# A change to a kernel

A Trainium2 kernel in Tile. Each change is traced through the code before it is run; then its result is given, and at the end why.

## The inputs

From the reference program:

~~~python
D_MODEL = 1024
BATCH = 1
SEQ = 1024
DEPTH = 1
DEC_BATCH = 1
DEC_SEQ = 64
PAST_LEN = 512
CHUNK = 64
Q_BLOCK = 128
GLA_HEADS = 4
GLA_DK = D_MODEL // 2 // GLA_HEADS
GLA_DV = D_MODEL // GLA_HEADS
GLA_QK = GLA_HEADS * GLA_DK
GLA_V = GLA_HEADS * GLA_DV
GLA_GATE_RANK = 16
GLA_GATE_TEMP = 16.0
SB_HEADS = 8
SB_DH = D_MODEL // SB_HEADS
SB_W = SB_HEADS * SB_DH
D_FF = 2816
LN_EPS = 1e-5
DN_ALPHA = (2 * DEPTH) ** 0.25
DN_BETA = (8 * DEPTH) ** -0.25
SPLITS = (GLA_QK, GLA_QK, GLA_V, GLA_V, GLA_GATE_RANK, SB_W, SB_W, SB_W, D_MODEL, D_MODEL)
D_IN = sum(SPLITS)
SPLIT_POINTS = tuple(int(v) for v in np.cumsum(SPLITS)[:-1])
kernel_name = 'gla_stickbreaking_macaron_deepnorm_stream'
_drawn_inputs = setup_inputs
def setup_inputs(seed: int = 0) -> dict:
    key = jax.random.key(seed)
    ks = iter(jax.random.split(key, 32))
    def nrm(shape, scale):
        return jax.random.normal(next(ks), shape, jnp.float32) * scale
    L = DEPTH
    return {
        'x_prompt': nrm((BATCH, SEQ, D_MODEL), 1.0),
        'x_sample': nrm((DEC_BATCH, DEC_SEQ, D_MODEL), 1.0),
        'state_gla': nrm((L, DEC_BATCH, GLA_HEADS, GLA_DK, GLA_DV), 1.0),
        'cache_sb_k': nrm((L, DEC_BATCH, PAST_LEN, SB_HEADS, SB_DH), 1.0),
        'cache_sb_v': nrm((L, DEC_BATCH, PAST_LEN, SB_HEADS, SB_DH), 1.0),
        'ffn1_w_in': nrm((L, D_MODEL, 2 * D_FF), D_MODEL ** -0.5),
        'ffn1_w_out': nrm((L, D_FF, D_MODEL), D_FF ** -0.5 * DN_BETA),
        'ln1_g': 1.0 + nrm((L, D_MODEL), 0.02),
        'ln1_b': nrm((L, D_MODEL), 0.02),
        'w_in': nrm((L, D_MODEL, D_IN), D_MODEL ** -0.5),
        'w_gla_gate_up': nrm((L, GLA_GATE_RANK, GLA_QK), GLA_GATE_RANK ** -0.5),
        'b_gla_gate': nrm((L, GLA_QK), 0.1),
        'g_gla_norm': 1.0 + nrm((L, GLA_HEADS, GLA_DV), 0.02),
        'w_gla_o': nrm((L, GLA_V, D_MODEL), GLA_V ** -0.5),
        'w_sb_o': nrm((L, SB_W, D_MODEL), SB_W ** -0.5),
        'w_out': nrm((L, D_MODEL, D_MODEL), D_MODEL ** -0.5 * DN_BETA),
        'ln2_g': 1.0 + nrm((L, D_MODEL), 0.02),
        'ln2_b': nrm((L, D_MODEL), 0.02),
        'ffn2_w_in': nrm((L, D_MODEL, 2 * D_FF), D_MODEL ** -0.5),
        'ffn2_w_out': nrm((L, D_FF, D_MODEL), D_FF ** -0.5 * DN_BETA),
        'ln3_g': 1.0 + nrm((L, D_MODEL), 0.02),
        'ln3_b': nrm((L, D_MODEL), 0.02),
    }
def setup_inputs(seed=0):
    import zlib
    import numpy as np
    out = dict(_drawn_inputs(seed))
    spreads = {}
    factors = {'cache_sb_k': 98.4,
     'g_gla_norm': 70.292,
     'ln2_g': 2.814,
     'ln2_b': 2.841,
     'ln3_g': 25.734,
     'ln3_b': 23.91,
     'cache_sb_v': 6.162}
    for name, (base, spread) in spreads.items():
        noise = np.random.default_rng([zlib.crc32(name.encode()), seed]).standard_normal(out[name].shape)
        drawn = base * np.exp(spread * noise) if base else spread * noise
        out[name] = __import__('jax').numpy.asarray(drawn.astype(out[name].dtype))
    for name, factor in factors.items():
        out[name] = (out[name] * factor).astype(out[name].dtype)
    return out
~~~

## The kernel

This version passes the check below. Parts that the changes do not touch are left out, as marked.

~~~python
from contextlib import ExitStack
from itertools import chain
import numpy as np
import concourse.bacc as bacc
import concourse.bass as bass
import concourse.tile as tile
from concourse import mybir
from concourse._compat import with_exitstack
from concourse.bass_utils import run_bass_kernel_spmd
from concourse.masks import make_identity
F32 = mybir.dt.float32
F32R = mybir.dt.float32r
U8 = mybir.dt.uint8
AF = mybir.ActivationFunctionType
ALU = mybir.AluOpType
PSUM = bass.MemoryType.PSUM
DRAM = bass.MemoryType.DRAM
P = 128
D = 1024
KT = D // P
TP = 1024
TS = 64
T = TP + TS
PAST = 512
DFF = 2816
NH = DFF // P
ALPHA = 2.0 ** 0.25
# ... lines 28 to 33 stand in the diff
SBH = 8
C_GQ, C_GK, C_GV, C_GR, C_LR = 0, 512, 1024, 2048, 3072
C_SQ, C_SK, C_SV, C_GA, C_GB = 3088, 4112, 5136, 6160, 7184
QSCALE = 128.0 ** -0.5
INV_TEMP = 1.0 / 16.0
V_LN1G, V_LN1B, V_LN2G, V_LN2B, V_LN3G, V_LN3B, V_BG, V_GN = 0, 8, 16, 24, 32, 40, 48, 52
NV = 60
def f32(ap):
    return ap.bitcast(F32)
def weave(main, filler):
    due = 0.0
    for want in main:
        due += want
        while due > 0:
            got = next(filler, None)
            if got is None:
                due = 0.0
                break
            due -= got
def drain(gen, us=None):
    for got in gen:
        if us is not None:
            us -= got
            if us <= 0:
                return
def alternate(*gens):
    gens = list(gens)
    while gens:
        for g in list(gens):
            want = next(g, None)
            if want is None:
                gens.remove(g)
            else:
                yield want
def cost(n, w):
    return n * w / 2400.0
@with_exitstack
def tile_encoder_layer(
    ctx: ExitStack,
    tc: tile.TileContext,
    x, state, cache_k, cache_v, vecs, lnrows,
    f1_in, f1_out, w_in, w_up, w_ao, w_bo, w_o, f2_in, f2_out,
    y_out, k_out, v_out, gla_p, gla_s,
# ... lines 77 to 96 stand in the diff
    nc.gpsimd.memset(ones, 1.0 / D)
# ... lines 98 to 119 stand in the diff
        nc.sync.dma_start(out=wup[:16, :], in_=w_up)
        nc.sync.dma_start(out=wup[16:, :], in_=w_up)
        wlr = wp.tile([P, 1024], F32, name="raw", tag="raw", bufs=3)
        wlr = wlr[:, : KT * 16].rearrange("p (k m) -> p k m", m=16)
        nc.sync.dma_start(
            out=wlr, in_=w_in[:, C_LR : C_LR + 16].rearrange("(k p) m -> p k m", p=P)
        )
        nc.scalar.copy(wlr2[:, :, :16], wlr)
# ... lines 128 to 134 stand in the diff
        )
        nc.vector.tensor_copy(causal, mf)
        for a in atts:
            nc.vector.memset(a, 0.0)
    def wraw(src, r0, c0):
        raw = wp.tile([P, 1024], F32, name="raw", tag="raw", bufs=3)
        rv = raw.rearrange("p (k m) -> p k m", m=256)
        nc.sync.dma_start(
            out=rv,
            in_=src[r0 : r0 + 512, c0 : c0 + 256].rearrange("(k p) m -> p k m", p=P),
        )
        return rv
    def wslot():
        wh = wp.tile([P, 1024], F32R, name="wh", tag="wh", bufs=4)
        wl = wp.tile([P, 1024], F32R, name="wl", tag="wl", bufs=4)
        return wh, wl
    def wsplit(oh, ol, src):
        nc.scalar.copy(oh, src)
        nc.gpsimd.tensor_tensor(ol, src, f32(oh), op=ALU.subtract)
    def wpair(src, c0):
        raws = [wraw(src, 0, c0), wraw(src, 512, c0)]
        out = []
        for j in range(2):
            wh, wl = wslot()
            wh = wh.rearrange("p (k m) -> p k m", m=P)
            wl = wl.rearrange("p (k m) -> p k m", m=P)
            for h in range(2):
                ks = slice(4 * h, 4 * h + 4)
# ... lines 163 to 165 left out
    def wtile(src, c0):
        raw = wp.tile([P, 1024], F32, name="raw", tag="raw", bufs=3)
        rv = raw.rearrange("p (k m) -> p k m", m=P)
        nc.sync.dma_start(out=rv, in_=src[:, c0 : c0 + P].rearrange("(k p) m -> p k m", p=P))
        wh, wl = wslot()
        wh = wh.rearrange("p (k m) -> p k m", m=P)
        wl = wl.rearrange("p (k m) -> p k m", m=P)
        for ks in (slice(0, 4), slice(4, 8)):
            wsplit(wh[:, ks, :], wl[:, ks, :], rv[:, ks, :])
        return wh, wl
    def whalves(src, c0, r0s=(0, 512)):
        out = []
        for r0 in r0s:
            rv = wraw(src, r0, c0)
            wh, wl = wslot()
            wh = wh.rearrange("p (k m) -> p k m", m=256)
            wl = wl.rearrange("p (k m) -> p k m", m=256)
            wsplit(wh, wl, rv)
            out.append((wh, wl))
        return out
    def aslot(name, w):
        th = ap.tile([P, KT, 384], F32R, name=name + "h", tag=name + "h")
        tl = ap.tile([P, KT, 384], F32R, name=name + "l", tag=name + "l")
        return th[:, :, :w], tl[:, :, :w]
    def mm3(ps, wts, act, w):
        wh, wl = wts
        xh, xl = act
        for k in range(KT):
# ... lines 194 to 201 stand in the diff
                nc.tensor.matmul(ps[:, :w], ones, t, start=(i == 0), stop=(i == len(parts) - 1))
            return ps[:, :w]
        s, sp = tmp(w, "s"), tmp(w, "s")
        nc.vector.tensor_add(s, acc[:, 0, :], acc[:, 1, :])
        for m in range(2, 5):
            nc.vector.tensor_add(s, s, acc[:, m, :])
        nc.gpsimd.tensor_tensor(sp, acc[:, 5, :], acc[:, 6, :], op=ALU.add)
        nc.gpsimd.tensor_tensor(sp, sp, acc[:, 7, :], op=ALU.add)
        nc.vector.tensor_add(s, s, sp)
        yield waits[0]
        mean = stat([s])
        parts = []
        for m in range(KT):
            nc.vector.tensor_tensor(acc[:, m, :], acc[:, m, :], mean, op=ALU.subtract)
            sq = tmp(w, "s" if m in (0, 5) else "sq")
            nc.scalar.activation(sq, acc[:, m, :], AF.Square)
            if m in (0, 5):
                parts.append(sq)
            elif m < 5:
                nc.vector.tensor_add(parts[0], parts[0], sq)
            else:
                nc.gpsimd.tensor_tensor(parts[1], parts[1], sq, op=ALU.add)
        yield waits[1]
        nc.vector.tensor_add(parts[0], parts[0], parts[1])
        var = stat(parts[:1])
        rstd = tmp(w, "r")
        nc.scalar.activation(rstd, var, AF.Sqrt, bias=eps)
        nc.vector.reciprocal(rstd, rstd)
        for m in range(KT):
            nc.vector.scalar_tensor_tensor(
                acc[:, m, :], acc[:, m, :], vec(gi + m), rstd, op0=ALU.mult, op1=ALU.mult
            )
            nc.scalar.activation(acc[:, m, :], acc[:, m, :], AF.Identity, bias=vec(bi + m))
            emit(m)
    def norm_split(c, acc, gi, bi, out, waits, after=None):
        slots = []
        def emit(m):
            if not slots:
                slots.append(out())
            oh, ol = slots[0]
# ... lines 242 to 248 stand in the diff
                emit(m)
    def ffn(X, acc, w_i, w_u, hp, pf, staged):
        hid = {}
        def gate_up(wg, wu, j, cs):
            for c in cs:
                w = CHUNKS[c][1]
                psg = mmps()
                mm3(psg, wg, X[c], w)
                yield cost(24, w)
                psu = pf.tile([P, 512], F32, name="up", tag="up", bufs=4)
                mm3(psu, wu, X[c], w)
                sg = tmp(w, "sg")
                nc.scalar.activation(sg, psg[:, :w], AF.Silu)
                nc.vector.scalar_tensor_tensor(
                    sg, sg, 0.5, psu[:, :w], op0=ALU.mult, op1=ALU.mult
                )
                hh = hp.tile([P, w], F32R, name="hh", tag=f"hh{c}", bufs=5)
                hl = hp.tile([P, w], F32R, name="hl", tag=f"hl{c}", bufs=5)
                nc.scalar.copy(hh, sg)
                nc.vector.tensor_tensor(hl, sg, f32(hh), op=ALU.subtract)
                hid[j, c] = (hh, hl)
                yield cost(24, w)
# ... lines 271 to 277 left out
        def gate_up_tiles(js, cs):
            for j in js:
                load_tiles(j, cs)
                yield from gate_up(*pairs.pop((j, cs)), j, cs)
        flip = [0]
        def out_tiles(js, cs):
            n = len(js)
            from_parts = staged and js[0] == 0
            for mp in range(KT // 2):
                raw = wp.tile([P, 1024], F32, name="raw", tag="raw", bufs=3)
# ... lines 288 to 294 left out
                wh, wl = wslot()
                wh = wh.rearrange("p (k m) -> p k m", m=256)[:, :n, :]
                wl = wl.rearrange("p (k m) -> p k m", m=256)[:, :n, :]
# ... lines 298 to 304 left out
                        ps = mmps() if flip[0] else pf.tile([P, 512], F32, name="up", tag="up", bufs=4)
# ... lines 306 to 323 left out
        def first(stage):
            for c in ALLC:
                stage(c)
                if c == 0:
                    w0 = wtile(w_i, 0), wtile(w_i, DFF)
                if c == 1:
                    pairs[1, ALLC] = wtile(w_i, P), wtile(w_i, DFF + P)
                drain(gate_up(*w0, 0, (c,)))
        def middle(extra=lambda: None):
            drain(gate_up_tiles((4,), ALLC))
            for g in range(4):
                drain(out_tiles(tuple(range(4 * g, 4 * g + 4)), ALLC))
                if g < 3:
                    drain(gate_up_tiles(range(4 * g + 5, 4 * g + 9), ALLC))
            drain(gate_up_tiles((17,), ALLC))
            extra()
            drain(gate_up_tiles((18,), (0, 1)))
            drain(out_tiles((16, 17), ALLC))
            drain(gate_up_tiles((19, 20, 21), (0, 1)))
            drain(out_tiles((18, 19, 20, 21), (0, 1)))
        def last():
            load_tiles(18, (2,))
            return chain(gate_up_tiles((18, 19, 20, 21), (2,)), out_tiles((18, 19, 20, 21), (2,)))
        return first, gate_up_tiles, middle, last
    H = [None, None, None]
    def gate_tiles(c0, dst, pairs):
        wts = [wpair(w_in, c0 + pairs[0] * 256)]
        def run():
            for i, mp in enumerate(pairs):
                w2 = wts.pop() if i == 0 else wpair(w_in, c0 + mp * 256)
                for c, (t0, w) in reversed(list(enumerate(CHUNKS))):
                    for j in range(2):
# ... lines 356 to 361 left out
                        yield cost(24, w)
        return run()
    TT = [(t0 + i, min(P, w - i), c, i) for c, (t0, w) in enumerate(CHUNKS) for i in range(0, w, P)]
    def token_major(c0, evac, cs=ALLC):
        hv = whalves(w_in, c0)
        for ti, (t0, n, c, i) in enumerate(TT):
            if c not in cs:
                continue
            ps = mmps()
            hh, hl = H[c]
            for k in range(KT):
                wh, wl = hv[k // 4]
                wh, wl = wh[:, k % 4, :], wl[:, k % 4, :]
                a, b = hh[:, k, i : i + n], hl[:, k, i : i + n]
                nc.tensor.matmul(ps[:n, :256], a, wh, start=(k == 0), stop=False)
                nc.tensor.matmul(ps[:n, :256], b, wh, start=False, stop=False)
# ... lines 378 to 426 stand in the diff
        t0, w = CHUNKS[c]
        ps = mmps()
        hh, hl = H[c]
        for k in range(KT):
            nc.tensor.matmul(ps[:32, :w], wlr2[:, k, :], hh[:, k, :], start=(k == 0), stop=False)
            nc.tensor.matmul(ps[:16, :w], wlr2[:, k, :16], hl[:, k, :], start=False, stop=(k == KT - 1))
        nc.scalar.copy(glr[:, t0 : t0 + w], ps[:32, :w])
    def gtmp(w):
        t = gp0.tile([P, 384], F32, name="gt", tag="gt", bufs=5)
        return t[:, :w]
    def gla_gates(hd, c, el):
        t0, w = CHUNKS[c]
        n64 = w // C64
        bg = vec(V_BG + hd)
        ps = mmps()
        nc.tensor.matmul(
            ps[:, :w], wup[:, hd * P : (hd + 1) * P], glr[:, t0 : t0 + w], start=True, stop=True
# ... lines 444 to 470 left out
    def gla_tiles(pool):
        return dict(
            qs=pool.tile([P, T], F32, name="qs", tag="qs"),
            q2=pool.tile([P, TP // P, C64], F32, name="q2", tag="q2"),
            kk=pool.tile([P, 9, 3 * C64], F32, name="kk", tag="kk"),
            kdt=pool.tile([P, 9, P], F32, name="kdt", tag="kdt"),
            v=pool.tile([P, 9, 256], F32, name="v", tag="v"),
            sg=gp0.tile([P, 2, T], F32, name="sg", tag="sg"),
            el=pool.tile([P, 27, 1], F32, name="el", tag="el"),
        )
    def gla_v(hd, g, cs):
        def evac(ti, n, ps):
            nc.vector.tensor_copy(g["v"][:n, ti, :], ps[:n, :256])
        yield from token_major(C_GV + hd * 256, evac, cs)
    def gla_r(hd, g, cs):
        wr = wpair(w_in, C_GR + hd * 256)
        for i in range(2):
            for c in cs:
                t0, w = CHUNKS[c]
                ps = mmps()
                mm3(ps, wr[i], H[c], w)
                nc.scalar.activation(g["sg"][:, i, t0 : t0 + w], ps[:, :w], AF.Silu)
                yield cost(24, w)
    def gla_qk(hd, g, cs):
# ... lines 495 to 497 left out
        for ci, c in enumerate(cs):
# ... lines 499 to 501 left out
            n64, np = w // C64, w // P
            pr = slice(t0 // P, t0 // P + np)
            ev, od = slice(0, 2 * np, 2), slice(1, 2 * np, 2)
# ... lines 505 to 522 left out
            k, e, d, kk = c64(ps[:, :w]), c64(enb), c64(ed), g["kk"]
# ... lines 524 to 536 left out
            yield 0.6
            tr = stps()
            nfull = 0
            for i in range(0, w, P):
                n = min(P, w - i)
                nc.tensor.transpose(tr[:n, i : i + P], ed[:, i : i + n], ident)
                if n == P:
                    nfull += 1
                else:
                    nc.scalar.copy(g["kdt"][:n, (t0 + i) // P, :], tr[:n, i : i + P])
            nc.scalar.copy(
                g["kdt"][:, t0 // P : t0 // P + nfull, :],
                tr[:, : nfull * P].rearrange("p (c t) -> p c t", t=P),
            )
# ... lines 551 to 570 stand in the diff
    def gla_attend(hd, g, want):
        qs, q2, kk, kdt, v, sg, el = (g[k] for k in ("qs", "q2", "kk", "kdt", "v", "sg", "el"))
        S = [None]
        def scores(c, i):
            t0, w = CHUNKS[c]
            n = min(P, w - i)
            p = (t0 + i) // P
            if n < P:
# ... lines 579 to 581 left out
            nc.tensor.matmul(
                aps[:C64, :C64], kk[:, p, :C64], qs[:, t0 + i : t0 + i + C64], start=True, stop=True
            )
            if n == P:
                nc.tensor.matmul(aps[:, C64:P], kk[:, p, C64:], q2[:, p, :], start=True, stop=True)
            u = pg.tile([P, 512], F32, name="u", tag="u", bufs=2)[:, :256]
            nc.tensor.matmul(u, kdt[:n, p, :], v[:n, p, :], start=True, stop=True)
            att = atts[natt[0] % NATT]
# ... lines 590 to 615 left out
        def norm(c, oc):
            t0, w = CHUNKS[c]
            s0, s1 = tmp(w, "s"), tmp(w, "s")
# ... lines 619 to 622 left out
            st = stps()
# ... lines 624 to 636 left out
        pend = None
        cur = scores(*steps[0])
        yield want
        for si, (c, i) in enumerate(steps):
# ... lines 641 to 643 left out
            if pend is not None:
                next(pend, None)
                pend = None
# ... lines 647 to 655 left out
    for hd in range(GH):
# ... lines 657 to 663 left out
        drain(fill)
# ... lines 665 to 678 left out
        hi, lo = dst
        nc.scalar.copy(hi, ps)
        nc.vector.tensor_tensor(lo, ps, f32(hi), op=ALU.subtract)
# ... lines 682 to 684 left out
        for c, (t0, w) in enumerate(CHUNKS):
# ... lines 686 to 693 left out
        for c, (t0, w) in enumerate(CHUNKS):
# ... lines 695 to 714 left out
        for n0, n1 in zip(cuts, cuts[1:]):
# ... lines 716 to 722 left out
        for t, fill in ((kneg, 1.0), (w, 0.0)):
# ... lines 724 to 758 left out
        kc = wp.tile([P, 1024], F32, name="raw", tag="raw", bufs=3).rearrange("p (j n) -> p j n", n=PAST)
# ... lines 760 to 774 left out
        js = slice(j * P, (j + 1) * P)
# ... lines 776 to 784 left out
        for t0, n, c, i in TT + [(None,) * 4]:
# ... lines 786 to 806 left out
    drain(sb_qk(0, qk))
    drain(sb_v(0, v))
    for hd in range(SBH):
# ... lines 810 to 821 left out
        if hd in gates:
            fills.append(gate_tiles(*gates[hd]))
            total += 21.8 * len(gates[hd][2])
        fill = chain(*fills)
        weave(sb_attend(hd, *qk, v, cache, total / 20.0), fill)
        drain(fill)
# ... lines 828 to 833 left out
    acc = [None, None, None]
# ... lines 835 to 843 left out
        t0, w = CHUNKS[c]
        oh, ol = dst
        for k in range(0, KT, 2):
            raw = wp.tile([P, 1024], F32, name="raw", tag="raw", bufs=3)
# ... lines 848 to 854 left out
        for mp in range(KT // 2):
# ... lines 856 to 864 left out
        t0, w = CHUNKS[c]
# ... lines 866 to 902 left out
    def norm2(c, after=None):
        def out():
            H2[c] = slot(f"X{c}")(c)
            return H2[c]
        return norm_split(c, acc[c], V_LN2G, V_LN2B, out, WAITS[3 + c], after)
    load_a(0, slot_b)
    drain(bridge)
    load_a(1, slot("X2"))
    part = branch_a((0, 1))
    drain(part, 20.0)
    load_b(0)
    drain(part, 15.0)
    load_b(1)
    drain(part)
    drain(branch_b((0, 1), {0: slot_b, 1: slot("X2")}))
    part = project_out((0, 1))
    drain(part, 30.0)
    load_a(2, slot("X0"))
    drain(part)
    part = branch_a((2,))
    drain(part, 6.0)
    load_b(2)
    weave(norm2(0, part), part)
    part = branch_b((2,), {2: slot_b})
    weave(norm2(1), part)
    drain(part)
    drain(project_out((2,)))
    bp_close()
    hp, hp_close = open_pool("hp2")
    pf, pf_close = open_pool("pf2", space=PSUM)
    def y_slot(name):
        return ap.tile([P, KT * 384], F32, name="y" + name, tag=name)
    def norm3(c, gain, bias, rows):
        t0, w = CHUNKS[c]
        for j, i in enumerate(range(0, w, P)):
            n = min(P, w - i)
            ps = []
            for h in range(2):
                ps.append(pf.tile([P, 512], F32, name="up", tag="up", bufs=4))
# ... lines 942 to 945 left out
            st = tp.tile([P, 2, 6], F32, name="bn", tag="bn", bufs=2)
# ... lines 947 to 955 left out
            for h in range(2):
# ... lines 957 to 961 left out
                eng = nc.vector if c == 2 else nc.gpsimd
# ... lines 963 to 965 left out
    first, gate_up_tiles, middle, last = ffn(H2, acc, f2_in, f2_out, hp, pf, False)
    fill = gate_up_tiles((0, 1, 2, 3), (0, 1))
    weave(norm2(2), fill)
    drain(fill)
    drain(gate_up_tiles((0, 1, 2, 3), (2,)))
    middle()
    fill = last()
    gb = y_slot("X0h")
    for j, r in enumerate((V_LN3G, V_LN3B)):
        nc.sync.dma_start(
            out=gb[:, j * D : (j + 1) * D],
            in_=lnrows[j].partition_broadcast(P),
        )
    gain, bias = gb[:, :D], gb[:, D : 2 * D]
    weave(chain(norm3(0, gain, bias, y_slot("X0l")), norm3(1, gain, bias, y_slot("X1h"))), fill)
    drain(fill)
    drain(norm3(2, gain, bias, y_slot("X1l")))
# ... lines 983 to 988 stand in the diff
    w_in, w_gla_gate_up, b_gla_gate, g_gla_norm, w_gla_o, w_sb_o, w_out, ln2_g, ln2_b,
    ffn2_w_in, ffn2_w_out, ln3_g, ln3_b,
):
    rows = [ln1_g, ln1_b, ln2_g, ln2_b, ln3_g, ln3_b, b_gla_gate, g_gla_norm]
    ins = {
        "x": np.concatenate([np.asarray(x_prompt)[0], np.asarray(x_sample)[0]], axis=0).T,
        "state": np.asarray(state_gla)[0, 0],
        "cache_k": np.asarray(cache_sb_k)[0, 0].reshape(PAST, D).T,
# ... lines 997 to 1004 stand in the diff
        "w_bo": np.asarray(w_sb_o)[0],
        "w_o": np.asarray(w_out)[0],
        "f2_in": np.asarray(ffn2_w_in)[0],
        "f2_out": np.asarray(ffn2_w_out)[0],
    }
    outs = {
        "y": (T, D),
        "k_new": (D, T),
        "v_new": (T, D),
# ... lines 1014 to 1018 left out
    aps += [nc.dram_tensor(n, s, F32, kind="ExternalOutput").ap() for n, s in outs.items()]
# ... lines 1020 to 1024 left out
    y, kn, vn = res["y"], res["k_new"].T, res["v_new"]
# ... lines 1026 to 1036 left out
~~~

## The check

Each version is built for the chip and then run in the instruction-level simulator with its race detector on. The run must end, and the outputs must be finite and agree with the reference within bounds. A version can fail by a data race, a semaphore race, a deadlock, NaN or inf, wrong values, a read of memory that it has not written, or a refusal by the build. The simulator fills memory that was never written with NaN and refuses most reads of bytes that still belong to an earlier tile. Tile gives a tile its slot at its first write; tiles of one tag take their slots in the order in which the code first writes them, while other ready work may be reordered; a deadlock over slots is found when the kernel is built.

## Change 1, to the kernel above

~~~diff
--- before.py
+++ after.py
@@ -28,6 +28,9 @@
 EPS = 1e-5
 CHUNKS = [(0, 384), (384, 384), (768, 320)]
 ALLC = (0, 1, 2)
+HW = 272
+NP = NH // 2
+KH = [(0, 4), (4, 4), (8, 3)]
 WAITS = [(3.0, 7.0), (2.0, 10.0), (2.0, 7.0), (3.0, 10.0), (8.0, 13.0), (4.5, 13.0)]
 C64 = 64
 GH = 4
@@ -77,20 +80,17 @@
 ):
     nc = tc.nc
     cp = ctx.enter_context(tc.tile_pool(name="cp", bufs=1))
-    wp = ctx.enter_context(tc.tile_pool(name="wp", bufs=1))
-    tp = ctx.enter_context(tc.tile_pool(name="tp", bufs=1))
-    ap = ctx.enter_context(tc.tile_pool(name="ap", bufs=1))
     dr = ctx.enter_context(tc.tile_pool(name="dr", bufs=1, space=DRAM))
-    pm = ctx.enter_context(tc.tile_pool(name="pm", bufs=3, space=PSUM))
     pst = ctx.enter_context(tc.tile_pool(name="pst", bufs=1, space=PSUM))
     def open_pool(name, **kw):
-        pool = tc.tile_pool(name=name, bufs=1, **kw)
+        pool = tc.tile_pool(name=name, bufs=1, reuse_waits="tile", **kw)
         return pool.__enter__(), lambda: pool.__exit__(None, None, None)
     d_h = dr.tile([D, T], F32, name="d_h")
     d_oa = dr.tile([D, T], F32, name="d_oa")
     d_ob = dr.tile([D, T], F32, name="d_ob")
     d_ga = dr.tile([D, T], F32, name="d_ga")
     d_gb = dr.tile([D, T], F32, name="d_gb")
+    d_hc = [dr.tile([P, 2, NP, 2 * HW], F32, name=f"d_hc{i}") for i in range(7)]
     ident = cp.tile([P, P], F32, name="ident")
     make_identity(nc, ident)
     ones = cp.tile([P, P], F32, name="ones")
@@ -98,22 +98,19 @@
     eps = cp.tile([P, 1], F32, name="eps")
     nc.gpsimd.memset(eps, EPS)
     vc = cp.tile([P, NV], F32, name="vc")
-    BUFS = {"s": 4, "sq": 3, "sg": 2, "r": 1}
+    temps = [None, None]
+    TW = [384]
     def tmp(w, tag):
-        t = tp.tile([P, 384], F32, name=tag, tag=tag, bufs=BUFS[tag])
+        pool, bufs = temps
+        t = pool.tile([P, TW[0]], F32, name=tag, tag=tag, bufs=bufs[tag])
         return t[:, :w]
     def mmps():
-        return pm.tile([P, 512], F32, name="mm", tag="mm")
+        return pm.tile([P, 512], F32, name="mm", tag="mm", bufs=3)
     def stps():
         return pst.tile([P, 512], F32, name="st", tag="st")
     def vec(i):
         return vc[:, i : i + 1]
-    wup = cp.tile([32, 512], F32, name="wup")
-    wlr2 = cp.tile([P, KT, 32], F32R, name="wlr2")
-    scan_mask = cp.tile([P, 384], F32, name="scan_mask")
-    causal = cp.tile([P, P], U8, name="causal")
     NATT = 3
-    atts = [cp.tile([P, P], F32, name=f"att{i}", tag=f"att{i}") for i in range(NATT)]
     def load_vectors():
         nc.sync.dma_start(out=vc, in_=vecs)
     def gla_constants():
@@ -128,7 +125,7 @@
         nc.vector.tensor_tensor(wlr2[:, :, 16:], wlr, f32(wlr2[:, :, :16]), op=ALU.subtract)
         nc.gpsimd.memset(scan_mask, 1.0)
         nc.gpsimd.memset(scan_mask.rearrange("p (c t) -> p c t", t=C64)[:, :, 0:1], 0.0)
-        mf = tmp(P, "r")
+        mf = tp.tile([P, 384], F32, name="r", tag="r")[:, :P]
         nc.gpsimd.memset(mf, 1.0)
         nc.gpsimd.affine_select(
             out=mf, in_=mf, pattern=[[1, P]], compare_op=ALU.is_ge, fill=0.0, base=0, channel_multiplier=-1
@@ -194,8 +191,7 @@
             nc.tensor.matmul(ps[:, :w], wh[:, k, :], xh[:, k, :], start=(k == 0), stop=False)
             nc.tensor.matmul(ps[:, :w], wh[:, k, :], xl[:, k, :], start=False, stop=False)
             nc.tensor.matmul(ps[:, :w], wl[:, k, :], xh[:, k, :], start=False, stop=(k == KT - 1))
-    def layer_norm(c, acc, gi, bi, emit, waits):
-        w = CHUNKS[c][1]
+    def layer_norm(w, acc, gi, bi, emit, waits):
         def stat(parts):
             ps = stps()
             for i, t in enumerate(parts):
@@ -242,7 +238,8 @@
             nc.scalar.copy(oh[:, m, :], acc[:, m, :])
             eng = nc.gpsimd if m % 2 else nc.vector
             eng.tensor_tensor(ol[:, m, :], acc[:, m, :], f32(oh[:, m, :]), op=ALU.subtract)
-        yield from layer_norm(c, acc, gi, bi, emit if after is None else lambda m: None, waits)
+        w = CHUNKS[c][1]
+        yield from layer_norm(w, acc, gi, bi, emit if after is None else lambda m: None, waits)
         if after is not None:
             drain(after)
             for m in range(KT):
@@ -378,49 +375,443 @@
                 nc.tensor.matmul(ps[:n, :256], a, wl, start=False, stop=(k == KT - 1))
             evac(ti, n, ps)
             yield cost(24, 256)
-    hp, hp_close = open_pool("hp")
-    pf, pf_close = open_pool("pf", space=PSUM)
-    xp, xp_close = open_pool("xp")
+    NPROD = 7
+    ORDER = {0: (0, 1, 5, 3, 2, 4, 6), 1: (2, 3, 4, 6, 0, 1, 5)}
+    ws, ws_close = open_pool("ws")
+    xa, xa_close = open_pool("xa")
+    xb, xb_close = open_pool("xb")
+    pq, pq_close = open_pool("pq", space=PSUM)
+    p1, p1_close = open_pool("p1", side="right")
+    def wform(src, n, eng):
+        wh = ws.tile([P, 4, P], F32R, name="wh", tag="wh", bufs=6)[:, :n, :]
+        wl = ws.tile([P, 4, P], F32R, name="wl", tag="wl", bufs=6)[:, :n, :]
+        nc.scalar.copy(wh, src)
+        eng.tensor_tensor(wl, src, f32(wh), op=ALU.subtract)
+        return wh, wl
+    def in_forms(A):
+        def add(a, b):
+            t = ws.tile([P, 4, P], F32, name="sm", tag="sm", bufs=2)
+            nc.vector.tensor_tensor(t, a, b, op=ALU.add)
+            return t
+        a11, a12, a21, a22 = A
+        yield wform(a11, 4, nc.gpsimd)
+        yield wform(a12, 4, nc.gpsimd)
+        s1 = add(a21, a22)
+        s2 = add(a11, s1)
+        yield wform(s2, 4, nc.vector)
+        yield wform(s1, 4, nc.vector)
+        f7 = wform(add(a11, a21), 4, nc.vector)
+        nc.vector.tensor_tensor(s2, s2, a12, op=ALU.add)
+        yield f7
+        yield wform(a22, 4, nc.gpsimd)
+        yield wform(s2, 4, nc.vector)
+    def ahead(gen, n):
+        from collections import deque
+        q = deque()
+        done = [False]
+        def pull():
+            if not done[0]:
+                try:
+                    q.append(next(gen))
+                except StopIteration:
+                    done[0] = True
+        for _ in range(n):
+            pull()
+        while q:
+            yield q.popleft()
+            pull()
+    def load_in(j, g):
+        raw = ws.tile([P, 1024], F32, name="raw", tag="raw", bufs=3)
+        r0 = (2 * j + g) * P
+        nc.sync.dma_start(out=raw, in_=f1_in[r0 : r0 + P, :])
+        v = raw.rearrange("p (k m) -> p k m", m=P)
+        return [v[:, :4], v[:, 4:]]
+    def load_gate_up(j):
+        return load_in(j, 0) + load_in(j, 1)
+    def xc_tile(c, i, dtype=F32R):
+        return (xa, xb)[c].tile([P, 2, 4 * HW], dtype, name=f"xc{i}", tag=f"xc{i}")
+    XC = {c: {i: xc_tile(c, i) for i in (0, 1, 4, 5, 6)} for c in range(2)}
+    raws = {c: {i: xc_tile(c, i, F32) for i in (2, 3)} for c in range(2)}
+    RAW = {(0, 0): (2, 0), (0, 1): (3, 0), (1, 1): (2, 1), (1, 0): (3, 1)}
+    b12 = {
+        c: [p1.tile([P, 4 * HW], F32R, name="b12", tag=tag, bufs=3) for tag in tags]
+        for c, tags in enumerate((("st", "st"), ("st", "hd")))
+    }
+    def raw_x(c, j, t):
+        i, h = RAW[j, t]
+        return raws[c][i][:, h, :]
+    def split(hi, lo, src, eng):
+        nc.scalar.copy(hi, src)
+        eng.tensor_tensor(lo, src, f32(hi), op=ALU.subtract)
+    def load_x(c, j, t):
+        t0 = (2 * c + t) * HW
+        nc.sync.dma_start(
+            out=raw_x(c, j, t).rearrange("p (k w) -> p k w", w=HW),
+            in_=x[j * 512 : (j + 1) * 512, t0 : t0 + HW].rearrange("(k p) w -> p k w", p=P),
+        )
+    def plain_x(c, j, t, eng):
+        i = {(0, 0): 0, (1, 0): 1, (1, 1): 6}.get((j, t))
+        if i is None:
+            hi, lo = b12[c]
+        else:
+            hi, lo = XC[c][i][:, 0, :], XC[c][i][:, 1, :]
+        split(hi, lo, raw_x(c, j, t), eng)
+    def combine_x(c, lo_eng):
+        sub = ALU.subtract
+        parts = []
+        for k in range(2):
+            ks = slice(k * 2 * HW, (k + 1) * 2 * HW)
+            r11, r12, r21, r22 = (raw_x(c, j, t)[:, ks] for j in range(2) for t in range(2))
+            tags = (("s1", 1), ("u2", 1), ("u3", 1), ("v", 1)) if k else (("g2", 1),) + (("ht", 3),) * 3
+            n1, t3, t2, t4 = (
+                p1.tile([P, 2, HW], F32, name=t, tag=t, bufs=n).rearrange("p a b -> p (a b)") for t, n in tags
+            )
+            nc.vector.tensor_tensor(n1, r11, r12, op=sub)
+            nc.vector.tensor_tensor(t3, r22, r12, op=sub)
+            nc.vector.tensor_tensor(t2, r22, n1, op=ALU.add)
+            nc.vector.tensor_tensor(t4, t2, r21, op=sub)
+            parts.append((ks, n1, t3, t2, t4))
+        for i in (2, 3):
+            XC[c][i] = xc_tile(c, i)
+        for ks, n1, t3, t2, t4 in parts:
+            hi, lo = XC[c][2][:, 0, ks], XC[c][2][:, 1, ks]
+            nc.scalar.mul(hi, t2, -1.0)
+            nc.vector.scalar_tensor_tensor(lo, t2, -1.0, f32(hi), op0=ALU.mult, op1=sub)
+            for i, t in ((3, n1), (4, t3), (5, t4)):
+                split(XC[c][i][:, 0, ks], XC[c][i][:, 1, ks], t, lo_eng)
+    def ev(tag):
+        return p1.tile([P, 2, HW], F32, name=tag, tag=tag)
+    hid = {}
+    def hidden(j):
+        if j not in hid:
+            hid[j] = p1.tile([P, 4 * HW], F32, name="hd", tag="hd", bufs=3).rearrange(
+                "p (t c w) -> p t c w", t=2, c=2
+            )
+        return hid[j]
+    def mm4(o, w, xh, xl, start, stop):
+        kw = dict(skip_group_check=True)
+        wh, wl = w
+        for k in range(4):
+            s = slice(k * HW, (k + 1) * HW)
+            nc.tensor.matmul(o, wh[:, k, :], xh[:, s], start=(start and k == 0), stop=False, **kw)
+            nc.tensor.matmul(o, wh[:, k, :], xl[:, s], start=False, stop=False, **kw)
+            nc.tensor.matmul(o, wl[:, k, :], xh[:, s], start=False, stop=(stop and k == 3), **kw)
+    def plain_gate_up(j, c, forms):
+        h = hidden(j)
+        def xs(jj, t):
+            i = {(0, 0): 0, (1, 0): 1, (1, 1): 6}.get((jj, t))
+            return b12[c] if i is None else (XC[c][i][:, 0, :], XC[c][i][:, 1, :])
+        banks = []
+        for g in range(2):
+            bank = pq.tile([P, 2, 512], F32, name="qb", tag="qb", bufs=2)
+            banks.append(bank)
+            w = forms[2 * g : 2 * g + 2]
+            for t in range(2):
+                for jj in range(2):
+                    mm4(bank[:, t, :HW], w[jj], *xs(jj, t), start=(jj == 0), stop=(jj == 1))
+            if g == 0:
+                g1 = ev("g1")
+                nc.scalar.activation(g1, bank[:, :, :HW], AF.Silu)
+        nc.vector.scalar_tensor_tensor(
+            h[:, :, c, :], g1, 0.5, banks[1][:, :, :HW], op0=ALU.mult, op1=ALU.mult
+        )
+    def gate_up(j, forms):
+        h = hidden(j)
+        a = pq.tile([P, 2, 512], F32, name="qa", tag="qa")
+        b = None
+        s1, u2, u3, g1, g2, v = (ev(n) for n in ("s1", "u2", "u3", "g1", "g2", "v"))
+        for i in range(NPROD):
+            w = next(forms)
+            if i in (1, 3):
+                b = pq.tile([P, 2, 512], F32, name="qb", tag="qb", bufs=2)
+            bank = a if i in (0, 2, 4, 5) else b
+            for c in range(2):
+                t = XC[c][i]
+                mm4(bank[:, c, :HW], w, t[:, 0, :], t[:, 1, :], start=i in (0, 1, 3), stop=True)
+            ps = bank[:, :, :HW]
+            if i == 0:
+                nc.scalar.copy(s1, ps)
+            elif i == 1:
+                nc.vector.tensor_tensor(g1, s1, ps, op=ALU.add)
+                nc.scalar.activation(g1, g1, AF.Silu)
+            elif i == 2:
+                nc.scalar.copy(u2, ps)
+            elif i == 4:
+                nc.scalar.copy(u3, ps)
+                nc.vector.tensor_tensor(v, u3, b[:, :, :HW], op=ALU.add)
+            elif i == 5:
+                nc.vector.scalar_tensor_tensor(h[:, 0], g1, -0.5, ps, op0=ALU.mult, op1=ALU.mult)
+            elif i == 6:
+                nc.vector.tensor_tensor(g2, u2, ps, op=ALU.add)
+                nc.scalar.activation(g2, g2, AF.Silu)
+                nc.vector.scalar_tensor_tensor(h[:, 1], v, -0.5, g2, op0=ALU.mult, op1=ALU.mult)
+            yield
+    def hidden_forms(p):
+        lo, hi = hid.pop(2 * p), hid.pop(2 * p + 1)
+        send = []
+        def flush():
+            while send:
+                i, st = send.pop()
+                nc.scalar.dma_start(out=d_hc[i][:, :, p, :], in_=f32(st).rearrange("p (c e) -> p c e", c=2))
+        def out(i, src, neg=False):
+            flush()
+            st = p1.tile([P, 4 * HW], F32R, name="st", tag="st", bufs=3)
+            v = st.rearrange("p (c h w) -> p c h w", c=2, h=2)
+            if neg:
+                nc.scalar.mul(v[:, :, 0, :], src, -1.0)
+                nc.vector.scalar_tensor_tensor(
+                    v[:, :, 1, :], src, -1.0, f32(v[:, :, 0, :]), op0=ALU.mult, op1=ALU.subtract
+                )
+            else:
+                nc.scalar.copy(v[:, :, 0, :], src)
+                nc.gpsimd.tensor_tensor(v[:, :, 1, :], src, f32(v[:, :, 0, :]), op=ALU.subtract)
+            send.append((i, st))
+        def two(a, b, op):
+            t = p1.tile([P, 2, HW], F32, name="ht", tag="ht", bufs=3)
+            nc.vector.tensor_tensor(t, a, b, op=op)
+            return t
+        b11, b12_, b21, b22 = lo[:, 0], lo[:, 1], hi[:, 0], hi[:, 1]
+        out(0, b11)
+        yield
+        n1 = two(b11, b12_, ALU.subtract)
+        out(1, b21)
+        yield
+        out(3, n1)
+        t2 = two(b22, n1, ALU.add)
+        yield
+        t4 = two(t2, b21, ALU.subtract)
+        out(5, t4)
+        yield
+        out(2, t2, True)
+        yield
+        out(4, two(b22, b12_, ALU.subtract))
+        yield
+        out(6, b22)
+        flush()
+        yield
+    gate = load_in(0, 0)
+    for jt in ((0, 0), (1, 0), (0, 1), (1, 1)):
+        load_x(0, *jt)
+    up = load_in(0, 1)
+    forms = []
+    forms.append(wform(gate[0], 4, nc.gpsimd))
+    plain_x(0, 0, 0, nc.vector)
+    forms.append(wform(gate[1], 4, nc.gpsimd))
+    plain_x(0, 1, 0, nc.vector)
+    plain_x(0, 0, 1, nc.vector)
+    plain_x(0, 1, 1, nc.vector)
+    forms += [wform(t, 4, nc.gpsimd) for t in up]
+    plain_gate_up(0, 0, forms)
+    for jt in ((0, 0), (1, 0), (0, 1), (1, 1)):
+        load_x(1, *jt)
+    for jt in ((0, 0), (1, 0), (0, 1), (1, 1)):
+        plain_x(1, *jt, nc.vector)
+    plain_gate_up(0, 1, forms)
+    forms = [wform(t, 4, nc.gpsimd) for t in load_gate_up(1)]
+    plain_gate_up(1, 0, forms)
+    combine_x(0, nc.vector)
+    plain_gate_up(1, 1, forms)
+    combine_x(1, nc.gpsimd)
+    js = range(2, NH)
+    forms = ahead((f for j in js for f in in_forms(load_gate_up(j))), 4)
+    pend = hidden_forms(0)
+    for j in js:
+        for _ in gate_up(j, forms):
+            next(pend, None)
+        if j % 2:
+            drain(pend)
+            pend = hidden_forms(j // 2)
+    drain(pend)
+    p1_close()
+    xb_close()
+    xa_close()
+    pq_close()
+    f2, f2_close = open_pool("f2")
+    pq, pq_close = open_pool("pq", space=PSUM)
+    acp, acp_close = open_pool("acp", side="right")
+    acc = [acp.tile([P, KT, 2 * HW], F32, name=f"acc{c}", tag=f"acc{c}") for c in range(2)]
+    lnp, lnp_close = open_pool("lnp", side="right")
+    temps[:] = lnp, {"s": 3, "sq": 2, "r": 1}
+    TW[0] = HW
+    A = {}
+    for ij in ((0, 0), (0, 1), (1, 1)):
+        A[ij] = f2.tile([P, 4, NP * P], F32, name="a%d%d" % ij, tag="a%d%d" % ij)
+    hf = {}
+    def load_hf(c, s, part):
+        i = ORDER[c][s]
+        if (c, s) not in hf:
+            par = (7 * c + s) % 2
+            hf[c, s] = f2.tile([P, NP, 2, HW], F32R, name=f"hf{par}", tag=f"hf{par}")
+        t = hf[c, s].rearrange("p k h w -> p k (h w)")
+        nc.sync.dma_start(out=f32(t[:, part, :]), in_=d_hc[i][:, c, part, :])
+    def load_block(ij):
+        for mp in range(4):
+            r0 = ((2 * ij[0] + ij[1]) * 4 + mp) * P
+            nc.sync.dma_start(out=A[ij][:, mp, :], in_=f1_out[r0 : r0 + P, :])
+    def load_acc(c):
+        for m in range(0, KT, 2):
+            nc.sync.dma_start(
+                out=acc[c][:, m : m + 2, :],
+                in_=x[m * P : (m + 2) * P, c * 2 * HW : (c + 1) * 2 * HW].rearrange("(k p) w -> p k w", p=P),
+            )
+    most, rest, whole = slice(0, NP - 1), slice(NP - 1, NP), slice(0, NP)
+    load_hf(0, 0, most)
+    load_block((0, 0))
+    load_hf(0, 1, most)
+    A[1, 0] = f2.tile([P, 4, NP * P], F32, name="a10", tag="a10")
+    load_block((0, 1))
+    load_hf(0, 0, rest)
+    load_hf(0, 1, rest)
+    load_acc(0)
+    load_block((1, 1))
+    load_block((1, 0))
+    FROM = {0: (0, 0), 1: (0, 1), 2: (0, 0), 3: (1, 1), 4: (1, 0), 5: (1, 1), 6: (0, 1)}
+    def units(c, s):
+        if (c, s) == (0, 0):
+            return [(mp, kh) for kh in KH for mp in range(4)]
+        return [(mp, kh) for mp in range(4) for kh in KH]
+    def out_forms():
+        n = 0
+        for c in range(2):
+            for s, i in enumerate(ORDER[c]):
+                if c == 1 and s in (2, 3, 4):
+                    load_block({2: (0, 0), 3: (1, 1), 4: (0, 1)}[s])
+                for mp, (k0, kn) in units(c, s):
+                    def blk(ij):
+                        return A[ij][:, mp, k0 * P : (k0 + kn) * P].rearrange("p (k m) -> p k m", m=P)
+                    def plus(a, b):
+                        nc.vector.tensor_tensor(blk(a), blk(a), blk(b), op=ALU.add)
+                    if c == 0 and i == 2:
+                        plus((0, 0), (1, 1))
+                    n += 1
+                    yield wform(blk(FROM[i]), kn, nc.vector if n % 5 in (1, 3) else nc.gpsimd)
+                    if c == 0:
+                        if i == 5:
+                            plus((1, 1), (1, 0))
+                        elif i == 3:
+                            plus((1, 0), (0, 0))
+                        elif i == 4:
+                            plus((0, 1), (0, 0))
+    def outs():
+        forms = ahead(out_forms(), 4)
+        banks = [None] * 4
+        fresh = [[True] * 4, [True] * 4]
+        for c in range(2):
+            seen = set()
+            def onto(m, h, ps, op):
+                a = acc[c][:, m, h * HW : (h + 1) * HW]
+                if (m, h) not in seen:
+                    seen.add((m, h))
+                    nc.vector.scalar_tensor_tensor(a, a, ALPHA, ps, op0=ALU.mult, op1=op)
+                else:
+                    nc.vector.tensor_tensor(a, a, ps, op=op)
+            for s, i in enumerate(ORDER[c]):
+                if (c, s) != (0, 0) and (c, s) != (1, 6):
+                    load_hf(*((c, s + 1) if s < 6 else (1, 0)), whole)
+                t = hf[c, s]
+                if c == 0 and s == 3:
+                    load_acc(1)
+                on_a = i in (0, 2, 4) or (c == 1 and i == 1)
+                new = i not in (2, 4, 1) if c == 0 else i not in (4, 1)
+                bank = None
+                for mp, (k0, kn) in units(c, s):
+                    wh, wl = next(forms)
+                    if k0 == 0:
+                        if on_a:
+                            if banks[mp] is None:
+                                banks[mp] = pq.tile([P, 512], F32, name=f"a{mp}", tag=f"a{mp}")
+                            bank = banks[mp]
+                        else:
+                            bank = pq.tile([P, 512], F32, name="b", tag="b", bufs=3)
+                    if on_a:
+                        bank = banks[mp]
+                    o = bank[:, :HW]
+                    acc_on = on_a and not new
+                    for k in range(kn):
+                        kk = k0 + k
+                        kw = dict(skip_group_check=True)
+                        xh, xl = t[:, kk, 0, :], t[:, kk, 1, :]
+                        nc.tensor.matmul(o, wh[:, k, :], xh, start=(kk == 0 and not acc_on), stop=False, **kw)
+                        nc.tensor.matmul(o, wh[:, k, :], xl, start=False, stop=False, **kw)
+                        nc.tensor.matmul(o, wl[:, k, :], xh, start=False, stop=(kk == NP - 1), **kw)
+                    if k0 + kn == NP:
+                        m = 2 * mp
+                        add, sub = ALU.add, ALU.subtract
+                        if i == 0:
+                            if c == 0:
+                                onto(m, 0, o, add)
+                            else:
+                                onto(m, 1, o, add)
+                                onto(m + 1, 0, o, sub)
+                                onto(m + 1, 1, o, sub)
+                        elif i == 1:
+                            onto(m, 0, o, add)
+                        elif i == 2:
+                            onto(m, 1, o, add)
+                        elif i == 3:
+                            onto(m, 1, o, add)
+                            onto(m + 1, 1, o, sub)
+                        elif i == 4:
+                            onto(m + 1, 0, o, sub)
+                            onto(m + 1, 1, o, sub)
+                        elif i == 5:
+                            onto(m + 1, 0, o, sub)
+                        else:
+                            onto(m, 1, o, add)
+                    yield c, cost(3 * kn, HW)
+    allouts = outs()
+    load_vectors()
+    first = []
+    for c, us in allouts:
+        if c == 1:
+            first.append(us)
+            break
+    fill = chain(first, (us for _, us in allouts))
+    H = [None, None, None]
     X = [None, None, None]
-    acc = [None, None, None]
-    def stage(c):
-        t0, w = CHUNKS[c]
-        xh, xl = aslot(f"X{c}", w)
-        for k in range(0, KT, 2):
-            xt = xp.tile([P, 2, 384], F32, name="xt", tag="xt", bufs=8)[:, :, :w]
-            nc.sync.dma_start(
-                out=xt, in_=x[k * P : (k + 2) * P, t0 : t0 + w].rearrange("(k p) w -> p k w", p=P)
-            )
-            nc.scalar.copy(xh[:, k : k + 2, :], xt)
-            nc.vector.tensor_tensor(
-                xl[:, k : k + 2, :], xt, f32(xh[:, k : k + 2, :]), op=ALU.subtract
-            )
-        X[c] = (xh, xl)
-    first, gate_up_tiles, middle, last = ffn(X, acc, f1_in, f1_out, hp, pf, True)
-    first(stage)
-    xp_close()
-    acp, acp_close = open_pool("acp", side="right")
-    for c in ALLC:
-        acc[c] = acp.tile([P, KT, CHUNKS[c][1]], F32, name=f"acc{c}", tag=f"acc{c}")
-    def finish1(c):
-        t0, w = CHUNKS[c]
-        def out():
-            H[c] = aslot(f"X{c}", w)
-            return H[c]
-        yield from norm_split(c, acc[c], V_LN1G, V_LN1B, out, WAITS[c])
+    class View:
+        def __init__(self, t0, w):
+            self.c = t0 // (2 * HW)
+            self.t0, self.w = t0 - self.c * 2 * HW, w
+        def __getitem__(self, idx):
+            _, m, _ = idx
+            return acc[self.c][:, m, self.t0 : self.t0 + self.w]
+    def norm1(t0, w, emit, waits):
+        yield from layer_norm(w, View(t0, w), V_LN1G, V_LN1B, emit, waits)
         for m in range(0, KT, 4):
             nc.sync.dma_start(
                 out=d_h[m * P : (m + 4) * P, t0 : t0 + w].rearrange("(k p) w -> p k w", p=P),
-                in_=acc[c][:, m : m + 4, :],
+                in_=View(t0, w)[:, slice(m, m + 4), :],
             )
-    load_vectors()
-    drain(gate_up_tiles((1, 2, 3), ALLC))
-    middle(gla_constants)
-    fill = last()
-    weave(alternate(finish1(0), finish1(1)), fill)
+    def split1(t0, w, m, lo_eng):
+        c = next(c for c, (a, n) in enumerate(CHUNKS) if a <= t0 < a + n)
+        a = t0 - CHUNKS[c][0]
+        oh, ol = (t[:, m, a : a + w] for t in H[c])
+        src = View(t0, w)[:, m, :]
+        nc.scalar.copy(oh, src)
+        lo_eng.tensor_tensor(ol, src, f32(oh), op=ALU.subtract)
+    nothing = lambda m: None
+    weave(chain(norm1(0, HW, nothing, (20.0, 9.0)), norm1(HW, HW, nothing, (9.0, 9.0))), fill)
     drain(fill)
-    pf_close()
-    hp_close()
+    pq_close()
+    lnp_close()
+    f2_close()
+    ws_close()
+    wp, wp_close = open_pool("wp")
+    tp, tp_close = open_pool("tp")
+    ap, ap_close = open_pool("ap")
+    mc, mc_close = open_pool("mc")
+    pm, pm_close = open_pool("pm", space=PSUM)
+    for c in ALLC:
+        H[c] = aslot(f"X{c}", CHUNKS[c][1])
+    for t0, w in ((0, 384), (384, 160)):
+        for m in range(KT):
+            split1(t0, w, m, nc.gpsimd if m % 2 else nc.vector)
+    wup = mc.tile([32, 512], F32, name="wup")
+    wlr2 = mc.tile([P, KT, 32], F32R, name="wlr2")
+    scan_mask = mc.tile([P, 384], F32, name="scan_mask")
+    causal = mc.tile([P, P], U8, name="causal")
+    atts = [mc.tile([P, P], F32, name=f"att{i}", tag=f"att{i}") for i in range(NATT)]
     gp0, gp0_close = open_pool("gp0")
     glr = gp0.tile([32, T], F32, name="glr")
     def low_rank(c):
@@ -551,20 +942,26 @@
     def gla_early(g):
         low_rank(0)
         yield 2.6
-        low_rank(1)
-        yield 2.6
-        yield from gla_v(0, g, (0, 1))
-        yield from gla_qk(0, g, (0, 1))
-        yield from gla_r(0, g, (0, 1))
+        yield from gla_v(0, g, (0,))
+        yield from gla_qk(0, g, (0,))
+        yield from gla_r(0, g, (0,))
+    def emit1(t0, w):
+        def emit(m):
+            split1(t0, w, m, nc.gpsimd if m % 2 else nc.vector)
+        return emit
+    temps[:] = tp, {"s": 4, "sq": 3, "sg": 2, "r": 1}
+    TW[0] = 384
+    gla_constants()
     g = gla_tiles(gp0)
     fill = gla_early(g)
-    weave(finish1(2), fill)
+    weave(chain(norm1(544, 224, emit1(544, 224), (3.0, 6.0)), norm1(768, 320, emit1(768, 320), (3.0, 6.0))), fill)
     acp_close()
     drain(fill)
+    low_rank(1)
     low_rank(2)
-    drain(gla_v(0, g, (2,)))
-    drain(gla_qk(0, g, (2,)))
-    drain(gla_r(0, g, (2,)))
+    drain(gla_v(0, g, (1, 2)))
+    drain(gla_qk(0, g, (1, 2)))
+    drain(gla_r(0, g, (1, 2)))
     gp1, gp1_close = open_pool("gp1")
     pg, pg_close = open_pool("pg", space=PSUM)
     natt = [0]
@@ -983,6 +1380,11 @@
     pf_close()
     hp_close()
     ac2_close()
+    mc_close()
+    ap_close()
+    tp_close()
+    wp_close()
+    pm_close()
 def kernel(
     x_prompt, x_sample, state_gla, cache_sb_k, cache_sb_v,
     ffn1_w_in, ffn1_w_out, ln1_g, ln1_b,
@@ -997,8 +1399,10 @@
         "cache_v": np.asarray(cache_sb_v)[0, 0].reshape(PAST, D),
         "vecs": np.concatenate([np.asarray(r).reshape(-1, P) for r in rows], axis=0).T,
         "lnrows": np.concatenate([np.asarray(ln3_g), np.asarray(ln3_b)], axis=0),
-        "f1_in": np.asarray(ffn1_w_in)[0],
-        "f1_out": np.asarray(ffn1_w_out)[0],
+        "f1_in": np.asarray(ffn1_w_in)[0]
+        .reshape(KT, P, 2, NH, P).transpose(3, 2, 1, 0, 4).reshape(NH * 2 * P, D),
+        "f1_out": np.asarray(ffn1_w_out)[0]
+        .reshape(NP, 2, P, 4, 2, P).transpose(4, 1, 3, 2, 0, 5).reshape(16 * P, NP * P),
         "w_in": np.asarray(w_in)[0],
         "w_up": np.asarray(w_gla_gate_up)[0],
         "w_ao": np.asarray(w_gla_o)[0],
~~~

### Trace

1. Diff, hunk by hunk.
   - Constants: HW=272, NP=11, KH=(0,4),(4,4),(8,3).
   - Pools: `wp`, `tp`, `ap`, `pm` move later. `open_pool` gains `reuse_waits="tile"`. Seven DRAM tiles `d_hc` appear.
   - `tmp` takes its pool from `temps`; `wup`, `wlr2`, masks and `atts` move to `mc`; `mf` uses `tp` tag "r".
   - `layer_norm` takes `w` instead of `c`.
   - FFN1 becomes a seven-product scheme: `ws`, `xa`, `xb`, `p1`, `pq` (qa, qb), then `f2`, `acp`, `lnp`, a second `pq` (a0..a3, b).
   - `norm1`, `split1`, `View` replace `finish1`; `gla_early` works on chunk 0 only.
   - Closes are added at the end; the host permutes `f1_in` and `f1_out`.

2. Are the PSUM banks enough? First phase: `pst` 1, qa 2, qb 2×2 = 4, total 7. Second: `pst` 1, a0..a3 4, b 3, total 8. `pm` opens after `pq_close()`, so later 1+3+4 (`up`) = 8.

3. SBUF, phase one. `ws`: raw 12288, wh 12288, wl 12288, sm 4096 = 40960. `xa`+`xb`: 14×8704 = 121856. `p1`: st 13056, hd 13056, six evacuation tags 13056, ht 6528 = 45696. `cp`: 512+512+4+240 = 1268. Sum 209780, under about 208 KiB.

4. SBUF, phase two. `ws` 40960, A 4×22528 = 90112, hf 2×23936 = 47872, acc 34816, `lnp` 6528, `cp` 1268: 221556. That is above about 208 KiB. Is it a refusal? The passing version at `weave(finish1(2), fill)` holds at least `wp` 45056, `tp` 15360, `ap` 73728, `cp` 7540, `acp` 34816 and `gp0` 48000 (gt 7680, glr 4352, qs 4352, q2 2048, kk 6912, kdt 4608, v 9216, sg 8704, el 128): 224500. It builds, so this kernel's limit is at least that; the line that sets it is left out. 221556 fits below it, and the new version's GLA moment has the same sum, since `mc` only takes bytes out of `cp`.

5. Gate/up algebra. Call the gate halves a11, a12 and the negated up halves a21, a22. Weight forms: a11, a12, `s2` = -S2, `s1` = -S1, a11+up0 = S3, up1, a12+`s2` = S4. Inputs: b11, b21, -T2, `n1` = -T1, T3, T4, b22. Products: P1, P2, P6, P5, P7, -P4, P3. Bank a holds P1, then U2 (i=2), U3 (i=4), U3-P4 (i=5). Bank b holds P2; a fresh one holds P5, then P5+P3 (i=6). `g1` = P1+P2, `g2` = U2+P5+P3, `v` = U3+P5. Up results are negative, and the -0.5 factors restore them. Signs close.

6. Accumulate flags: `start=i in (0, 1, 3)` with k==0. qa is 4 KiB and c=0, c=1 use offset 0 and 512 floats, so each has its own bank. The Trainium skill's PSUM page says the first-matmul flag clears bits over the whole bank; no second group shares one here. Products 2, 4, 5 and 6 find their bits set.

7. The `sm` tag has two slots: `s1`, `s2`, then the f7 sum. The third takes `s1`'s slot after `wform(s1)`, while `s2` keeps its own until S4. `s2` is altered after `wform(s2...)`, a tracked write-after-read. wh has six slots; `ahead(...,4)` pulls only after the current form's matmuls are emitted, so at most five are live. For j=0 and 1, eight forms pass through, the later four after `plain_gate_up(0, 1, forms)`.

8. hd slots: first writes go hidden(0), `b12[1]` low, hidden(1). hidden(2) takes a released slot: b12's last use is `plain_gate_up(1, 1, forms)`, emitted earlier. hidden(3) needs hidden(0), released by `hidden_forms(0)`, whose seven yields match j=2's seven `next(pend, None)`. Middle: hidden(5) needs 2, consumed while j=4 runs. Last: j=21, then `drain(pend)` for p=10. The st slots first hold three b12 tiles, all read before `out(0, ...)` in j=2.

9. `combine_x` retags xc2/xc3: could the new tile overwrite raw x still needed? Both k trips compute n1, t3, t2, t4 into g2/ht and s1/u2/u3/v before `XC[c][i] = xc_tile(c, i)`. All raw reads precede the first write, and b12, XC0, XC1, XC6 are copies. Closed.

10. Layouts. `f1_in` rows are (j, g, p), columns (kt, m), as `r0 = (2 * j + g) * P` reads. `f1_out` rows are (out parity, K parity, mp, p), columns (pair, m), as `load_block` reads. `st` is (c, h, w), stored as `d_hc[i][:, c, p, :]` with e=544, and `hf` reads it as (h w). Order from the ACT-queue store to the SP-queue load matters: the DMA page says no queue order serves, only the completion semaphore; Tile tracks `dr` tiles and emits that wait. Ranges `most` 0..9, `rest` 10 and `whole` cover exactly the pairs written.

11. Output weights, c=0. i=5 uses a11, then a11+=a10 (S1 form); i=3 uses it, then a10+=a00; i=2 first does a00+=a11; i=4 uses a10, then a01+=a00; i=6 uses a01. The closures run after the yield with that trip's own mp and k0. c=1 first uses the sums (2, 3, 4, 6). Reloads come at s=2 (a00, last used s=0), s=3 (a11, last used s=1), s=4 (a01, last used s=3), before products 0, 5, 1.

12. Output sums. c=0: C11 = P1+P2; C12 = U2+P5+P3; the odd rows subtract U3, product 5 and P5 properly. c=1: bank a holds P6, then P6+P7; i=0 restarts it with P1, added to (m,1) and subtracted from both odd halves; i=1 gives P1+P2 to (m,0). Every half's first update multiplies by ALPHA once, through `seen`.

13. Could slot order deadlock on hf? Parity is (7c+s)%2: (0,6) is 0 and (1,0) is 1. At step s the load of s+1 takes the slot of s-1, whose matmuls are already emitted. The s=4 block load waits on s=3 forms, whose matmuls need hf(1,3), loaded ahead on the queue. No cycle.

14. Norms. Ranges (0,272), (272,272), (544,224), (768,320) cover 1088. `View` maps 544 to c=1 offset 0, and 768 to offset 224. The first two norms need acc[0], whose updates are all emitted before the first c==1 yield. `H[1]` gets columns 0..159, then 160..383 from `emit1`; only chunk 0 is read by `gla_early`, and `low_rank(1)` comes after. `gla_constants()` writes `wlr2`, the masks and `atts` before that. `lnp` "s" has three slots: the fourth request reuses `sp`, last read before the mean matmul.

15. Operands: no GpSimd operand is PSUM; every new VectorE operation takes at most one PSUM input, and all SBUF inputs start at partition 0. `reuse_waits` and the builder's view of F32R data written through a bitcast DMA are not covered by any printed line.

16. Forecast: no fault found. The riskiest access is the `hf` load of `d_hc` data stored from another queue, closed by Tile's dependency on the DRAM tile. Residual risks are the new pool argument, the space total and rounding growth.

Verdict before the run: it passes the check (chance of passing: 77 in 100).

### Result

The version passed the check. It also gave the right result on a Trainium2 chip.

## Why change 1 passed

A near version deadlocked:

~~~text
DeadlockException: Deadlock detected!
Tile hd_385 (needed by I-486, InstTensorScalarPtr from kernel.py::502) is waiting for a slot of tag 'hd' (without tag= or offset=, a tile's tag is its name) of pool 'p1' (bufs=3); all of that tag's slots are held by b12_258, b12_259, hd_148.
Tile qb_550 (needed by I-551, InstMatmult from kernel.py::483) is waiting for a slot of tag 'qb' (without tag= or offset=, a tile's tag is its name) of pool 'pq' (bufs=2); all of that tag's slots are held by qb_437, qb_499.
[cut]
~~~

From that version to this one (the hunks that bear on the fault; 2 others are left out):

~~~diff
--- before.py
+++ after.py
@@ -429,12 +429,16 @@
     def load_gate_up(j):
         return load_in(j, 0) + load_in(j, 1)
-    XC = {
-        c: [(xa, xb)[c].tile([P, 2, 4 * HW], F32R, name=f"xc{i}", tag=f"xc{i}") for i in range(NPROD)]
-        for c in range(2)
+    def xc_tile(c, i, dtype=F32R):
+        return (xa, xb)[c].tile([P, 2, 4 * HW], dtype, name=f"xc{i}", tag=f"xc{i}")
+    XC = {c: {i: xc_tile(c, i) for i in (0, 1, 4, 5, 6)} for c in range(2)}
+    raws = {c: {i: xc_tile(c, i, F32) for i in (2, 3)} for c in range(2)}
+    RAW = {(0, 0): (2, 0), (0, 1): (3, 0), (1, 1): (2, 1), (1, 0): (3, 1)}
+    b12 = {
+        c: [p1.tile([P, 4 * HW], F32R, name="b12", tag=tag, bufs=3) for tag in tags]
+        for c, tags in enumerate((("st", "st"), ("st", "hd")))
     }
-    RAW = {(0, 0): 3, (0, 1): 4, (1, 1): 2, (1, 0): 5}
-    b12 = {}
-    def low(c, i):
-        return f32(XC[c][i])[:, 1, :]
+    def raw_x(c, j, t):
+        i, h = RAW[j, t]
+        return raws[c][i][:, h, :]
     def split(hi, lo, src, eng):
         nc.scalar.copy(hi, src)
@@ -449,22 +453,31 @@
         i = {(0, 0): 0, (1, 0): 1, (1, 1): 6}.get((j, t))
         if i is None:
-            tag = ("st", "hd")[c]
-            b12[c] = [p1.tile([P, 4 * HW], F32R, name="b12", tag=tag, bufs=3) for _ in range(2)]
             hi, lo = b12[c]
         else:
             hi, lo = XC[c][i][:, 0, :], XC[c][i][:, 1, :]
-        split(hi, lo, low(c, RAW[j, t]), eng)
-    def combine_x(c, eng):
-        eng.tensor_tensor(low(c, 3), low(c, 3), low(c, 4), op=ALU.subtract)
-        eng.tensor_tensor(low(c, 4), low(c, 2), low(c, 4), op=ALU.subtract)
-        eng.tensor_tensor(low(c, 2), low(c, 2), low(c, 3), op=ALU.add)
-        eng.tensor_tensor(low(c, 5), low(c, 2), low(c, 5), op=ALU.subtract)
-        t = XC[c][2]
-        nc.scalar.mul(t[:, 0, :], low(c, 2), -1.0)
-        nc.vector.scalar_tensor_tensor(
-            t[:, 1, :], low(c, 2), -1.0, f32(t[:, 0, :]), op0=ALU.mult, op1=ALU.subtract
-        )
-        for i in (3, 4, 5):
-            split(XC[c][i][:, 0, :], XC[c][i][:, 1, :], low(c, i), eng)
+        split(hi, lo, raw_x(c, j, t), eng)
+    def combine_x(c, lo_eng):
+        sub = ALU.subtract
+        parts = []
+        for k in range(2):
+            ks = slice(k * 2 * HW, (k + 1) * 2 * HW)
+            r11, r12, r21, r22 = (raw_x(c, j, t)[:, ks] for j in range(2) for t in range(2))
+            tags = (("s1", 1), ("u2", 1), ("u3", 1), ("v", 1)) if k else (("g2", 1),) + (("ht", 3),) * 3
+            n1, t3, t2, t4 = (
+                p1.tile([P, 2, HW], F32, name=t, tag=t, bufs=n).rearrange("p a b -> p (a b)") for t, n in tags
+            )
+            nc.vector.tensor_tensor(n1, r11, r12, op=sub)
+            nc.vector.tensor_tensor(t3, r22, r12, op=sub)
+            nc.vector.tensor_tensor(t2, r22, n1, op=ALU.add)
+            nc.vector.tensor_tensor(t4, t2, r21, op=sub)
+            parts.append((ks, n1, t3, t2, t4))
+        for i in (2, 3):
+            XC[c][i] = xc_tile(c, i)
+        for ks, n1, t3, t2, t4 in parts:
+            hi, lo = XC[c][2][:, 0, ks], XC[c][2][:, 1, ks]
+            nc.scalar.mul(hi, t2, -1.0)
+            nc.vector.scalar_tensor_tensor(lo, t2, -1.0, f32(hi), op0=ALU.mult, op1=sub)
+            for i, t in ((3, n1), (4, t3), (5, t4)):
+                split(XC[c][i][:, 0, ks], XC[c][i][:, 1, ks], t, lo_eng)
     def ev(tag):
         return p1.tile([P, 2, HW], F32, name=tag, tag=tag)
~~~

The easiest place to break is the three `hd` slots. They are first written by `hidden(0)`, then by chunk 1's `b12`, then by `hidden(1)`, whose write is in `plain_gate_up(1, 0, forms)`. Chunk 1's `b12` is last read one call later, in `plain_gate_up(1, 1, forms)`.

The near version had `tag = ("st", "hd")[c]` and made two tiles of that tag, so chunk 1's high and low parts both sat in `hd`. The message shows exactly that: `b12_258`, `b12_259`, `hd_148` hold all three slots, while `hd_385`, which in code order can only be `hidden(1)`, waits. The second line gives the other half. The numbers fit the printed `plain_gate_up`: 48 matmuls lie between `qb_437` and the stuck multiply I-486, so `qb_437` is the second bank of `plain_gate_up(1, 0, forms)`, held until that multiply reads it. The old `combine_x(0, ...)` has 12 instructions, so `qb_499` is the first bank of `plain_gate_up(1, 1, forms)`; it likely stays held because its Silu needs the single `g1` slot, which the stuck multiply has still to read. `qb_550` is the second bank of that same call, for the last matmuls that read `b12`, and it waits for a slot.

`(("st", "st"), ("st", "hd"))` puts three `b12` tiles in `st` and one in `hd`, so `hidden(1)` gets the third slot at once. The `st` tiles are all last read before `out(0, b11)` asks for a slot in j=2. The rule that a tag's slots go in order of first write is Tile's as stated with the check; that these free only after their last reader fits the message.

The trace in hindsight. The forecast was right. Step 8 decided it: its order "hidden(0), `b12[1]` low, hidden(1)" is the one that the near version broke, and its later `hd` and `st` turns recount correctly. It did not follow the `qb` half of the cycle, and step 16 named the `d_hc` load as riskiest instead.

The sums 209780 and 221556, the products and the slot turns all recount.

Steps 4 and 15 rested on unprinted matters: the space limit and `reuse_waits`. The run settles both for this kernel. The build accepted the phase that step 4 adds up to 221556 bytes, which is above the 208 KiB (212992) that the Trainium skill's SBUF page gives as usable after a 16 KiB descriptor scratch, but below the 224 KiB (229376) that it gives as active; the line that sets this kernel's limit is not printed.

To carry over. When a change parks temporary tiles in another tile's tag, list that tag's first writes in code order against each holder's last reader, and check whether that reader itself waits, through PSUM slots, on the tile that is waiting.
